# A change to a kernel

A Trainium2 kernel in Tile. Each change is traced through the code before it is run; then its result is given, and at the end why.

## The inputs

From the reference program:

~~~python
D_MODEL = 1024
BATCH = 1
SEQ = 256
DEPTH = 2
CHUNK = 64
N_A_LAYERS = DEPTH // 2
N_B_LAYERS = DEPTH - N_A_LAYERS
A_HEADS = 8
A_HEAD_K = 128
A_HEAD_V = 128
A_QK_WIDTH = A_HEADS * A_HEAD_K
A_V_WIDTH = A_HEADS * A_HEAD_V
A_CONV = 4
A_CONV_WIDTH = 2 * A_QK_WIDTH + A_V_WIDTH
A_IN_WIDTH = 2 * A_QK_WIDTH + 2 * A_V_WIDTH + 2 * A_HEADS
B_HEADS = 16
B_HEAD_DIM = 64
B_WIDTH = B_HEADS * B_HEAD_DIM
LEFT_CHUNKS = 8
BAND = (LEFT_CHUNKS + 1) * CHUNK
REL_CLIP = 256
FFN_DIM = 2816
FFN_CONV = 3
EPS = 1e-6
NEG_INF = -1e30
DEPTH_2 = 1
CTX_LEN = 256
GRID_W = 64
RET_HEADS = 4
RET_DK = 128
RET_DV = 128
RET_CHUNK = 128
RET_W = RET_HEADS * RET_DV
RET_SCALE = RET_DK ** -0.5
ATT_HEADS = 8
ATT_KV_HEADS = 2
ATT_GROUP = ATT_HEADS // ATT_KV_HEADS
ATT_HD = 64
ATT_W = ATT_HEADS * ATT_HD
ATT_SCALE = ATT_HD ** -0.5
Q_BLOCK = 128
MIX_W = RET_W + ATT_W
D_FF = 4 * D_MODEL
ROPE_BASE = 10000.0
RQ_OFF = 0
RK_OFF = RQ_OFF + RET_HEADS * RET_DK
RG_OFF = RV_OFF + RET_W
def setup_inputs(seed=0):
    out = dict(first_inputs(seed))
    for name, value in second_inputs(seed + 1).items():
        if name != "x":
            out[name + "_2"] = value
    return out
def setup_inputs(seed=0):
    import zlib
    import numpy as np
    out = dict(_drawn_inputs(seed))
    spreads = {}
    factors = {'a_out_norm': 4.377,
     'kv_norm': 8.0,
     'b_norm': 8.0,
     'b_rel_bias': 4.945,
     'f_norm': 2.922,
     'f_conv_b': 5.925,
     'final_norm': 2.784,
     'norm1_g_2': 8.0,
     'norm2_g_2': 8.0,
     'ret_gn_g_2': 8.0,
     'q_norm_g_2': 8.0,
     'k_norm_g_2': 8.0,
     'final_norm_g_2': 2.738}
    for name, (base, spread) in spreads.items():
        noise = np.random.default_rng([zlib.crc32(name.encode()), seed]).standard_normal(out[name].shape)
        drawn = base * np.exp(spread * noise) if base else spread * noise
        out[name] = jnp.asarray(drawn.astype(out[name].dtype))
    for name, factor in factors.items():
        out[name] = (out[name] * factor).astype(out[name].dtype)
    return out
~~~

## The kernel

This version passes the check below. Parts that the changes do not touch are left out, as marked.

~~~python
from contextlib import ExitStack, contextmanager
import numpy as np
import concourse.bass as bass
import concourse.tile as tile
from concourse import bacc, mybir
from concourse._compat import with_exitstack
from concourse.bass_utils import run_bass_kernel_spmd
F32 = mybir.dt.float32
F32R = mybir.dt.float32r
AF = mybir.ActivationFunctionType
ALU = mybir.AluOpType
AX = mybir.AxisListType
PSUM = bass.MemoryType.PSUM
S = 256
D = 1024
KD = 8
FF = 2816
KF = 22
FF2 = 4096
EPS = 1e-6
NVW = 1
XGN = (4, 3, 4)
PARTS = 4
KROLE = "rp:a,kp:z,kk:p,kq:p,vp:a"
# ... lines 25 to 31 stand in the diff
_off = 0
for _n, _w in [("gains", 72), ("a_conv", 96), ("a_on", 1), ("A_log", 8), ("ba_bias", 1), ("ba_sgn", 1),
               ("f_conv0", 132), ("f_conv1", 132), ("f_b0", 44), ("f_b1", 44), ("b_mod", 48),
               ("gn", 4), ("qg", 64), ("kg", 64), ("rate", 8)]:
    COLS[_n] = (_off, _w)
    _off += _w
NPAR = _off
NPAR0 = COLS["f_conv0"][0]
CMAT = ["tri", "suf", "maskM", "maskA", "lo16"]
def const_mats():
# ... lines 42 to 49 left out
    return np.ascontiguousarray(np.concatenate([m[n] for n in CMAT], axis=1))
def rope_consts():
# ... lines 52 to 58 left out
    aa = np.concatenate([row[:, None] * af, col[:, None] * af], axis=-1)
# ... lines 60 to 63 left out
    tab = np.concatenate(out, axis=-1)
    return np.ascontiguousarray(tab.reshape(2, 128, 384).transpose(1, 0, 2))
# ... lines 66 to 75 left out
def prep(x, a_norm, a_w_in, a_conv, a_A_log, a_dt_bias, a_out_norm, a_w_out, kv_norm, w_kv, b_norm,
# ... lines 77 to 91 left out
    parts = [col(a_norm[0]), col(f_norm[0]), col(f_norm[1]), col(kv_norm), col(b_norm[0]),
# ... lines 93 to 96 left out
    d["par"] = np.ascontiguousarray(np.concatenate(parts, axis=1))
    d["cm"] = const_mats()
    d["ident"] = np.eye(128, dtype=np.float32)
    d["rope"] = rope_consts()
# ... lines 101 to 104 left out
    d["w_a"] = units(np.concatenate([w[:, 1024:2048], w[:, 0:1024], w[:, 2048:4096]], axis=1), 256)
    d["w_ba"] = units(w[:, 4096:4112], 16)[0]
    d["w_ao"] = units(a_w_out[0], 256)
    for l in range(2):
        u = f_w_up[l].reshape(D, 2, KF, 128).transpose(0, 2, 1, 3).reshape(D, 2 * FF)
# ... lines 110 to 127 left out
    d["w_mod"] = np.ascontiguousarray(w_mod_2[0].T).reshape(48, 128, D)
# ... lines 129 to 131 left out
    aq = w[:, 2048:2560].reshape(D, 2, 4, 64).transpose(0, 2, 1, 3).reshape(D, 512)
    d["w_in2"] = units(np.concatenate([w[:, :2048], aq, w[:, 2560:]], axis=1), 256)
    wo = w_out_2[0]
    ao = wo[512:].reshape(2, 4, 64, D).transpose(1, 0, 2, 3).reshape(512, D)
    d["w_o2"] = units(np.concatenate([wo[:512], ao], axis=0), 256)
# ... lines 137 to 141 left out
def tile_kernel(ctx: ExitStack, tc: tile.TileContext, I: dict, out: bass.AP):
    nc = tc.nc
    V, A, T, G = nc.vector, nc.scalar, nc.tensor, nc.gpsimd
    tables = {AF.Silu: "silu_and_others", AF.Exp: "natural_log_exp_and_others",
# ... lines 146 to 150 left out
    def act(out, in_, func, **kw):
        def chain(i):
            if state["last"] is not None:
                tc.add_manual_dep(i.ins, state["last"].name, mybir.DependencyInfo(
                    mybir.DependencyClass.NoSync, mybir.DependencyReason.DATA), reason="table sets")
            state["last"] = i.ins
        name = tables.get(func)
        if name and name != state["set"]:
            chain(A.preload_act_table_set(name))
            state["set"] = name
        i = A.activation(out, in_, func, **kw)
        if name:
            chain(i)
        return i
    cst = ctx.enter_context(tc.tile_pool(name="cst", bufs=1))
    rawp = ctx.enter_context(tc.tile_pool(name="rawp", bufs=3))
    hip = ctx.enter_context(tc.tile_pool(name="hip", bufs=3))
    lop = ctx.enter_context(tc.tile_pool(name="lop", bufs=3))
    hp = ctx.enter_context(tc.tile_pool(name="hp", bufs=1))
    tp = ctx.enter_context(tc.tile_pool(name="tp", bufs=2))
    cur = {}
    pspool = ctx.enter_context(tc.tile_pool(name="ps", bufs=1, space=PSUM))
    used = {b: b for b in range(8)}
    def bank(role):
        b = min(cur["banks"][role], key=used.get)
        used[b] = max(used.values()) + 1
        return f"b{b}"
    def roles(**num):
        free = sorted(used, key=used.get)
        cur["banks"], cur["roles"] = {}, {}
        for role, (n, names) in num.items():
            cur["banks"][role], free = free[:n], free[n:]
            cur["roles"].update({name: role for name in names})
    def axp(shape, name="ax"):
        return pspool.tile(shape, F32, name=name, tag=bank(cur["roles"][name]))
    def mmp(name="mm"):
        return axp([128, 2, S], name)
# ... lines 188 to 191 left out
    def pc(name, i=0, n=1):
        o = COLS[name][0] + i
        return par0[:, o:o + n] if o < NPAR0 else par[:, o - NPAR0:o - NPAR0 + n]
# ... lines 195 to 198 left out
    G.memset(ones, 1.0)
    epst = cst.tile([128, 1], F32, name="epst", tag="epst")
    G.memset(epst, EPS)
    modp = ctx.enter_context(tc.tile_pool(name="modp", bufs=1))
    mod = modp.tile([128, 48], F32, name="mod", tag="mod")
    modc = modp.tile([128, 16], F32, name="modc", tag="modc")
    ident = modp.tile([128, 128], F32, name="ident", tag="ident")
    def bc_mid(ap, n):
        return ap.unsqueeze(1).to_broadcast([ap.shape[0], n, ap.shape[1]])
    def wload(src, kt, c, parts=1, before=None, dve=False, site=None):
        pool = min(POOLS.get(site, 0), kt)
        raw = rawp.tile([128, kt, c], F32, name="raw", tag="raw")
        hi = hip.tile([128, kt, c], F32R, name="whi", tag="whi")
        lo = lop.tile([128, kt, c], F32R, name="wlo", tag="wlo")
        for i in range(parts):
            ks = slice(i * kt // parts, (i + 1) * kt // parts)
            if before:
                before(i)
            nc.sync.dma_start(out=raw[:, ks], in_=src.rearrange("p (k c) -> p k c", k=kt)[:, ks])
            (V.tensor_copy if dve else A.copy)(hi[:, ks], raw[:, ks])
            cut = (i + 1) * kt // parts - (pool // parts)
            for E, a, b in ((V, i * kt // parts, cut), (G, cut, (i + 1) * kt // parts)):
                if a < b:
                    cur["lo"] = E.tensor_tensor(out=lo[:, a:b], in0=raw[:, a:b], in1=hi[:, a:b], op=ALU.subtract)
        return hi, lo
    def mm3(ps, lh, ll, rh, rl, first, last):
        T.matmul(ps, lh, rh, start=first, stop=False)
        T.matmul(ps, lh, rl, start=False, stop=False)
        T.matmul(ps, ll, rh, start=False, stop=last)
    def proj_T(w, x, kt=KD, c=256):
        (wh, wl), (xh, xl) = w, x
        ps = mmp()
        for j in range(c // 128):
            for k in range(kt):
                cs = slice(j * 128, j * 128 + 128)
# ... lines 234 to 236 left out
    def steps_T(w, x, ps, c=256):
        (wh, wl), (xh, xl) = w, x
        for j in range(c // 128):
            for k in range(KD):
                cs = slice(j * 128, j * 128 + 128)
                mm3(ps[:, j, :], wh[:, k, cs], wl[:, k, cs], xh[:, k, :], xl[:, k, :],
                    k == 0, k == KD - 1)
                if j + 1 < c // 128 or k + 1 < KD:
                    yield
    def steps_N(w, x, ps):
        (wh, wl), (xh, xl) = w, x
        for t in range(2):
            ts = slice(t * 128, t * 128 + 128)
            for k in range(KD):
                T.matmul(ps[:, t, :], xh[:, k, ts], wh[:, k, :], start=k == 0, stop=False)
                T.matmul(ps[:, t, :], xh[:, k, ts], wl[:, k, :], start=False, stop=False)
                T.matmul(ps[:, t, :], xl[:, k, ts], wh[:, k, :], start=False, stop=k == KD - 1)
                if not t or k + 1 < KD:
                    yield
    def proj_first(w, x, n=S):
        (wh, wl), (xh, xl) = w, x
        pj = [mmp().rearrange("p a b -> p (a b)")[:, 0:n] for _ in range(2)]
        for k in range(KD):
            for j in range(2):
                cs = slice(j * 128, j * 128 + 128)
                mm3(pj[j], wh[:, k, cs], wl[:, k, cs], xh[:, k, :], xl[:, k, :], k == 0, k == KD - 1)
        return pj
    def proj_N(w, x):
        (wh, wl), (xh, xl) = w, x
        ps = mmp()
        for t in range(2):
            ts = slice(t * 128, t * 128 + 128)
            for k in range(KD):
                T.matmul(ps[:, t, :], xh[:, k, ts], wh[:, k, :], start=k == 0, stop=False)
                T.matmul(ps[:, t, :], xh[:, k, ts], wl[:, k, :], start=False, stop=False)
                T.matmul(ps[:, t, :], xl[:, k, ts], wh[:, k, :], start=False, stop=k == KD - 1)
        return ps
    def sumsq_add(acc, src, first, scale=None):
        n = src.shape[1]
        dst = acc if first else tp.tile([128, 2, S], F32, name="sq", tag="sq")[:, 0:n]
        if scale is None:
            act(dst, src, AF.Square)
# ... lines 279 to 283 left out
    def rstd_of(ps, n, shape, tag="rstd", bufs=1, pool=None, late=False):
        y = tp.tile(shape, F32, name="ry", tag="ry" + tag, bufs=bufs)
        act(y, ps, AF.Ln, bias=epst, scale=1.0 / n)
        act(y, y, AF.Exp, scale=-0.5)
# ... lines 288 to 295 left out
        V.scalar_tensor_tensor(out=t, in0=ps, scalar=n * EPS, in1=t, op0=ALU.add, op1=ALU.mult)
        V.tensor_scalar(out=t, in0=t, scalar1=-0.5 / n, scalar2=1.5, op0=ALU.mult, op1=ALU.add)
        V.tensor_tensor(out=t, in0=t, in1=y, op=ALU.mult)
        return t
    def fold(acc):
        V.tensor_tensor(out=acc[:, 0, :], in0=acc[:, 0, :], in1=acc[:, 1, :], op=ALU.add)
    def sumsq_last(acc, src, j, scale=None):
# ... lines 303 to 306 left out
        ps = axp([128, S], name)
# ... lines 308 to 355 left out
            (G if p < POOLS.get("X" + gname, 0) else V).tensor_tensor(out=xl[:, 2 * p:2 * p + 2, :], in0=xn, in1=xh[:, 2 * p:2 * p + 2, :],
                            op=ALU.subtract)
        return xh, xl
    def residual(h, u, ps, gate, js=(0, 1)):
# ... lines 360 to 376 left out
    def out_start(wname, x):
        w = wload(I[wname][0], KD, 256, site=f"{wname}0")
        pj = [mmp(), mmp()]
        seen = []
        def feed(*ks):
            for k in ks:
                seen.append(k)
                for j in range(2):
                    cs = slice(j * 128, j * 128 + 128)
                    mm3(pj[j][:, j, :], w[0][:, k, cs], w[1][:, k, cs], x[0][:, k, :], x[1][:, k, :],
                        len(seen) == 1, len(seen) == KD)
            return pj
        return feed
# ... lines 390 to 408 left out
    def delta(h):
# ... lines 410 to 413 left out
        with tc.tile_pool(name="dr", bufs=1, space=bass.MemoryType.DRAM) as dr, \
                tc.tile_pool(name="ph0", bufs=1) as ph, tc.tile_pool(name="ph0b", bufs=2) as pb:
# ... lines 416 to 446 left out
            sm = [128, 2, 16]
# ... lines 448 to 521 left out
            Xa = ph.tile([64, 16, 64], F32, name="X", tag="X")
# ... lines 523 to 560 left out
            def tokens(u):
# ... lines 562 to 566 left out
                for j in range(2):
                    for c in range(2):
                        hd = 2 * u + j
# ... lines 570 to 575 left out
                for j in range(2):
                    hd = 2 * u + j
# ... lines 578 to 585 left out
            def system(hg, c):
# ... lines 587 to 591 left out
                for hh in range(4):
                    hd = hg * 4 + hh
# ... lines 594 to 600 left out
                tri_ = ph.tile([128, 16, 16], F32, name="T", tag="bar")
# ... lines 602 to 647 left out
            def upper16():
                pp = axp(blk, "pp")
# ... lines 650 to 666 left out
            def upper32():
                pp = axp(blk, "pp")
# ... lines 669 to 680 left out
            def upper64(c):
                pp = axp([64, 8, 64], "pp")
# ... lines 683 to 685 left out
            def value(u):
# ... lines 687 to 694 left out
                for j in range(2):
                    for c in range(2):
                        hd = 2 * u + j
# ... lines 698 to 700 left out
            def chain(name, f, hg, dst, eng=A.copy):
                ps = axp(kv4, name)
                for hh in range(4):
                    ops = f(hh, 4 * hg + hh)
# ... lines 705 to 760 left out
    def conv_ffn(h, acc, xg, l, nxt, also, also_up, done=None):
        roles(mm=(7, ("mm",)), a=(1, ("ax",)))
        with tc.tile_pool(name=f"pf{l}", bufs=1) as ph, tc.tile_pool(name=f"pf{l}b", bufs=2) as pb:
# ... lines 764 to 768 left out
            for c in range(KF):
# ... lines 770 to 774 left out
                for j in range(2):
                    ch = j * KF + c
                    act(y[:, j, :], ps[:, j, :], AF.Identity, scale=pc(f"f_conv{l}", 88 + ch),
                                 bias=pc(f"f_b{l}", ch))
# ... lines 779 to 782 left out
                sg = pb.tile([128, S], F32, name="fsg", tag="fsg")
# ... lines 784 to 791 left out
    def down(wname, kt, x, h, gate=None, nxt=None, also=None, done=None):
        if not done:
            xg = xg_tiles() if nxt is not None else None
            acc = tp.tile([128, 2, S], F32, name="acc", tag="acc", bufs=1)
        xh, xl = x
        for u in range(4):
            pj = [mmp(), mmp()] if u in (0, 3) else [mmp()] * 2
            for i in range(4):
                j, b = (i // 2, i % 2) if u else (i % 2, i // 2)
                wh, wl = wload(I[wname][2 * (2 * u + j) + b], kt, 128, site=f"{wname}{4 * u + i}")
# ... lines 802 to 814 left out
    def chunk_attention(h, acc, xg):
        roles(mm=(3, ("mm",)), s=(2, ("sp",)), p=(2, ("pp",)), o=(1, ("op", "ax")))
        with tc.tile_pool(name="pa", bufs=1) as ph, tc.tile_pool(name="pab", bufs=2) as pb:
            ps0 = proj_first(wload(I["w_k"][0], KD, 256, site="k0"), xg)
            rstd = rstd_fin(acc)
            rcol = ph.tile([128, 2], F32, name="rcol", tag="rcol")
            rps = axp([128, 2])
# ... lines 822 to 828 left out
            vt = ph.tile([128, 2, D], F32, name="vt", tag="vt")
            oh = ph.tile([128, KD, S], F32R, name="oh", tag="oh")
            ol = ph.tile([128, KD, S], F32R, name="ol", tag="ol")
            for j in range(2):
                V.tensor_tensor(out=kT[:, j, :], in0=ps0[j], in1=rstd, op=ALU.mult)
            def key(u):
                ps = mmp()
                yield from steps_T(wload(I["w_k"][u], KD, 256, site=f"k{u}"), xg, ps)
                for j in range(2):
                    V.tensor_tensor(out=kT[:, 2 * u + j, :], in0=ps[:, j, :], in1=rstd, op=ALU.mult)
                yield
            def query(u):
                ps = mmp()
                yield from steps_T(wload(I["w_q"][u], KD, 256, site=f"q{u}"), xq, ps)
                A.copy(qT[:, 2 * u:2 * u + 2, :], ps)
                yield
            def value(u):
                ps = mmp()
                yield from steps_N(wload(I["w_v"][u], KD, 256, site=f"v{u}"), xg, ps)
                for t in range(2):
                    act(vt[:, t, 256 * u:256 * u + 256], ps[:, t, :], AF.Identity, scale=rcol[:, t:t + 1])
                yield
            def products():
                for step in L1UNITS.split()[1:]:
                    yield from {"K": key, "Q": query, "V": value}[step[0]](int(step[1]))
            stream = products()
            def fill(n):
                for _ in range(n):
                    next(stream, None)
            es = [slice(0, 64), slice(64, 128)]
            prob = {}
            def scores(cn):
                rb = pb.tile([128, 2, 384], F32, name="rb", tag="rb")
                nc.sync.dma_start(out=rb, in_=I["rb"][:, 2 * cn:2 * cn + 2, :])
                sps = [axp([128, 384], "sp") for _ in range(2)]
                for q, n in ((0, 128), (128, 256)):
                    for e, pr in enumerate(es):
                        T.matmul(sps[e][:, q:q + n], qT[pr, cn, q:q + 128], kT[pr, cn, 0:n],
                                 start=True, stop=True)
                prob[cn] = []
                for e in range(2):
                    s = pb.tile([128, 384], F32, name="s", tag="s", bufs=4)
                    V.scalar_tensor_tensor(out=s, in0=sps[e], scalar=0.125, in1=rb[:, e, :],
                                           op0=ALU.mult, op1=ALU.add)
                    mx = pb.tile([128, 2], F32, name="mx", tag="mx", bufs=4)
                    sm = pb.tile([128, 2], F32, name="sm", tag="sm", bufs=4)
                    for i, c in enumerate((slice(0, 128), slice(128, 384))):
                        V.tensor_reduce(out=mx[:, i:i + 1], in_=s[:, c], axis=AX.X, op=ALU.max, negate=True)
                        act(s[:, c], s[:, c], AF.Exp, bias=mx[:, i:i + 1], accum_out=sm[:, i:i + 1])
                    V.reciprocal(sm, sm)
                    for i, c in enumerate((slice(0, 128), slice(128, 384))):
                        V.tensor_scalar(out=s[:, c], in0=s[:, c], scalar1=sm[:, i:i + 1], scalar2=None,
                                        op0=ALU.mult)
                    prob[cn].append(s)
            pts = {}
            def transposed(cn):
                pts[cn] = []
                for e in range(2):
                    pp = axp([128, 384], "pp")
                    for j in range(3):
                        T.transpose(pp[:, 128 * j:128 * j + 128], prob[cn][e][:, 128 * j:128 * j + 128], ident)
                    pt = pb.tile([128, 384], F32, name="pt", tag=f"pt{e}")
                    A.copy(pt, pp)
                    pts[cn].append(pt)
            def weighted(cn):
                op = axp([128, S], "op")
                for q, t, c, first, last in ((0, 0, 0, True, True), (128, 0, 128, True, False),
                                             (128, 1, 256, False, True)):
                    for e, pr in enumerate(es):
                        vc = slice(cn * 128 + 64 * e, cn * 128 + 64 * e + 64)
                        T.matmul(op[pr, q:q + 128], vt[:, t, vc], pts[cn][e][:, c:c + 128],
                                 start=first, stop=last)
                A.copy(oh[:, cn, :], op)
                V.tensor_tensor(out=ol[:, cn, :], in0=op, in1=oh[:, cn, :], op=ALU.subtract)
            with tc.manual_schedule(engines={mybir.EngineType.PE}):
                fill(70)
                feed = None
                for n in range(8):
                    scores(n)
                    if n == 7:
                        feed = out_start("w_bo", (oh, ol))
                        feed(0, 1, 2, 3, 4)
                    else:
                        fill(5)
                    if n:
                        transposed(n - 1)
                        feed(5) if feed else fill(4)
                        weighted(n - 1)
                    else:
                        fill(4)
                    if n < 7:
                        fill(7)
                transposed(7)
                feed(6)
                weighted(7)
                first = feed(7)
            return out_residual("w_bo", (oh, ol), h, nxt=gain("f_norm1", 0, 8), first=first)
    def modulation(pool, cb, order):
        raws = []
        def load(j):
            raw = pool.tile([128, D], F32, name="mraw", tag="mraw", bufs=3)
            i = nc.sync.dma_start(out=raw, in_=I["w_mod"][j])
            if cur["lo"] is not None:
                after(i, cur["lo"])
            raws.append(raw)
        for j in order[:2]:
            load(j)
        for n, j in enumerate(order):
            lo = cur["lo"]
            if j < 16:
                junk = tp.tile([128, D], mybir.dt.bfloat16, name="junk", tag="sq")
                after(V.scalar_tensor_tensor(out=junk, in0=raws[n], scalar=1.0, in1=cb["cc"], op0=ALU.mult,
                                             op1=ALU.mult, accum_out=modc[:, j:j + 1]), lo)
            after(V.scalar_tensor_tensor(out=raws[n], in0=raws[n], scalar=1.0, in1=cb["c"], op0=ALU.mult,
                                         op1=ALU.mult, accum_out=mod[:, j:j + 1]), lo)
            if n + 2 < len(order):
                load(order[n + 2])
            yield
    def bg(n):
        for _ in range(n):
            next(cur["bg"], None)
    def mod_gain(pool, gname, m, i):
        gm = pool.tile([128, 8], F32, name="gm", tag="gm" + gname + str(i))
        V.scalar_tensor_tensor(out=gm, in0=m[:, 8 * i:8 * i + 8], scalar=1.0, in1=gain(gname, 0, 8),
                               op0=ALU.add, op1=ALU.mult)
        return gm
    cx = {}
    def context_split(ph):
        cT = ph.tile([128, KD, S], F32, name="cT", tag="xh")
        nc.sync.dma_start(out=cT, in_=I["ctxT"])
        V.tensor_tensor(out=modc, in0=modc, in1=pc("b_mod", 0, 16), op=ALU.add)
# ... lines 960 to 963 left out
        cx["x"] = split_mod(xg_tiles(), cT, rstd_fin(acc), mod_gain(ph, "norm1", modc, 1), modc)
    def context(ph):
        cx["kT"] = ph.tile([128, 4, S], F32, name="ckT", tag="ckT")
        cx["v"] = ph.tile([128, 2, 512], F32, name="cv", tag="ckv")
        cx["kall"] = ph.tile([128, 512], F32, name="kall", tag="kall")
        cx["vall"] = ph.tile([128, 4, 128], F32, name="vall", tag="vall")
    def tok_transpose(dst, src, n, name="tt"):
        ps = axp([128, n, S], name)
        for j in range(n):
            for t in range(2):
                T.transpose(ps[:, j, t * 128:t * 128 + 128], src[:, t, j * 128:j * 128 + 128], ident)
        A.copy(dst, ps)
    def head_rstd(pool, ps, n, tag):
# ... lines 977 to 979 left out
        V.tensor_reduce(out=ss, in_=sq.rearrange("p t (n d) -> p t n d", d=64), axis=AX.X, op=ALU.add)
        return rstd_of(ss, 64, [128, 2, n], "h" + tag)
    def rope(pool, ps, cos, sin, n, d, r=None):
        hf = d // 2
        x = ps.rearrange("p t (n d) -> p t n d", d=d)
        shp = [128, 2, n, d]
        if r is not None:
            xr = tp.tile(shp, F32, name="xr", tag="xn")
            V.tensor_tensor(out=xr, in0=x, in1=r.unsqueeze(3).to_broadcast(shp), op=ALU.mult)
            x = xr
        o = pool.tile([128, 2, n * d], F32, name="rot", tag="rot", bufs=2)
        o4 = o.rearrange("p t (n d) -> p t n d", d=d)
        V.tensor_tensor(out=o4, in0=x, in1=cos.unsqueeze(2).to_broadcast(shp), op=ALU.mult)
        b = tp.tile(shp, F32, name="rb", tag="sq")
        hs = [128, 2, n, hf]
        V.tensor_tensor(out=b[:, :, :, 0:hf], in0=x[:, :, :, hf:d],
                        in1=sin[:, :, 0:hf].unsqueeze(2).to_broadcast(hs), op=ALU.mult)
        V.tensor_tensor(out=b[:, :, :, hf:d], in0=x[:, :, :, 0:hf],
                        in1=sin[:, :, hf:d].unsqueeze(2).to_broadcast(hs), op=ALU.mult)
        V.tensor_tensor(out=o4, in0=o4, in1=b, op=ALU.add)
        return o
    def second(h, accs, mx):
        with tc.tile_pool(name="pt", bufs=1) as ph, tc.tile_pool(name="ptb", bufs=2) as pb:
            roles(mm=(2, ("mm",)), t=(1, ("tt", "ax")), s=(2, ("sp", "rs")), p=(2, ("pp", "ro", "rt")),
                  o=(1, ("op",)))
            rp = ph.tile([128, 2, 384], F32, name="rope", tag="rope")
            nc.sync.dma_start(out=rp, in_=I["rope"])
            rcos, rsin, acos, asin = (rp[:, :, 0:128], rp[:, :, 128:256], rp[:, :, 256:320],
# ... lines 1008 to 1013 left out
            r2 = rstd_of(ms, D, [128, S], pool=ph)
# ... lines 1015 to 1017 left out
            x2 = [mx.tile([128, KD, S + 2], F32R, name=n, tag=n) for n in ("x2h", "x2l")]
# ... lines 1019 to 1022 left out
            for u in range(2):
                ps = proj_N(wload(I["w_in2"][2 + u], KD, 256, site=f"c{2 + u}"), cx["x"])
                k = pb.tile([128, 2, 256], F32, name="ck", tag="rot")
                A.copy(k, ps)
                tok_transpose(cx["kT"][:, 2 * u:2 * u + 2, :], k, 2)
            for u in range(2):
                ps = proj_N(wload(I["w_in2"][4 + u], KD, 256, site=f"c{4 + u}"), cx["x"])
                A.copy(cx["v"][:, :, 256 * u:256 * u + 256], ps)
            ps = proj_N(wload(I["w_in2"][10], KD, 256, site="c10"), cx["x"])
            A.copy(cx["vall"][:, 0:2, :], ps[:, :, 128:256])
            r = head_rstd(ph, ps[:, :, 0:128], 2, "k")
            kc = pb.tile([128, 2, 2, 64], F32, name="kc", tag="rot")
            V.tensor_tensor(out=kc, in0=ps[:, :, 0:128].rearrange("p t (n d) -> p t n d", d=64),
                            in1=r.unsqueeze(3).to_broadcast([128, 2, 2, 64]), op=ALU.mult)
            kg4 = pc("kg", 0, 64).unsqueeze(1).to_broadcast([128, 4, 64])
            V.tensor_tensor(out=kc.rearrange("p t n d -> p (t n) d"),
                            in0=kc.rearrange("p t n d -> p (t n) d"), in1=kg4, op=ALU.mult)
# ... lines 1040 to 1051 stand in the diff
            y = ph.tile([128, 8], F32, name="lgy", tag="lgy")
            u1 = ph.tile([128, 8], F32, name="lgu", tag="lgu")
            act(y, pc("rate", 0, 8), AF.Exp)
            V.tensor_scalar(out=u1, in0=y, scalar1=-1.0, scalar2=1.0, op0=ALU.mult, op1=ALU.add)
            V.scalar_tensor_tensor(out=y, in0=u1, scalar=-1.0, in1=y, op0=ALU.add, op1=ALU.add)
            act(lg, u1, AF.Ln)
            V.reciprocal(u1, u1)
            V.tensor_tensor(out=y, in0=y, in1=u1, op=ALU.mult)
            V.tensor_tensor(out=lg, in0=lg, in1=y, op=ALU.subtract)
            lns = ph.tile([128, 1], F32, name="lns", tag="lns")
            G.memset(lns, float(np.log(128.0 ** -0.5)))
            nlg = ph.tile([128, 8], F32, name="nlg", tag="nlg")
            V.tensor_scalar(out=nlg, in0=lg, scalar1=-1.0, scalar2=None, op0=ALU.mult)
            lgc = ph.tile([128, 8], F32, name="lgc", tag="lgc")
            V.tensor_scalar(out=lgc, in0=lg, scalar1=256.0, scalar2=float(np.log(128.0 ** -0.5)),
                            op0=ALU.mult, op1=ALU.add)
            rqT = ph.tile([128, 4, S], F32, name="rqT", tag="rqT")
            rkT = ph.tile([128, 4, S], F32, name="rkT", tag="rkT")
            rv = ph.tile([128, 2, 512], F32, name="rv", tag="rv")
            sg = ph.tile([128, 2, 512], F32, name="sg", tag="sg")
            aqT = ph.tile([128, 4, S], F32, name="aqT", tag="aqT")
# ... lines 1073 to 1100 stand in the diff
                gl = pb.tile(c2, F32, name="gl", tag="gl")
                gx = pb.tile(c2, F32, name="gx", tag="gx")
                gt = tp.tile(c2, F32, name="gt", tag="xn")
                act(gt, ds[:, 1], AF.Identity, scale=gb)
                V.scalar_tensor_tensor(out=gl, in0=ds[:, 0], scalar=gf, in1=gt, op0=ALU.mult, op1=ALU.add)
                act(gl, gl, AF.Exp, bias=lns)
                for j in range(2):
                    dj = gl[:, j, 128 * j:128 * j + 128]
                    V.scalar_tensor_tensor(out=dj, in0=ident, scalar=128.0 ** -0.5, in1=dj,
                                           op0=ALU.mult, op1=ALU.add)
                gt = tp.tile(c2, F32, name="gt", tag="xn")
                act(gx, ds[:, 2], AF.Exp, scale=gf, bias=lgc[:, hd:hd + 1])
# ... lines 1113 to 1119 stand in the diff
                    rs = axp(c2, "rs")
                    for j in range(2):
# ... lines 1122 to 1127 stand in the diff
                    for j in range(4):
                        vv = cx["v"][:, j, vc] if j < 2 else rv[:, j - 2, vc]
                        T.matmul(ro[:, t, :], sT[:, j, 128 * t:128 * t + 128], vv,
                                 start=j == 0, stop=j == 3)
                mu = pb.tile([128, 2], F32, name="mu", tag="mu")
                V.tensor_reduce(out=mu, in_=ro, axis=AX.X, op=ALU.add)
                V.tensor_scalar(out=mu, in0=mu, scalar1=-1.0 / 128, scalar2=None, op0=ALU.mult)
                oc = pb.tile([128, 2, 128], F32, name="oc", tag="oc")
                os_ = tp.tile([128, 2, 128], F32, name="os", tag="sq")
                va = pb.tile([128, 2], F32, name="va", tag="va")
                for t in range(2):
                    act(oc[:, t, :], ro[:, t, :], AF.Identity, bias=mu[:, t:t + 1])
                    act(os_[:, t, :], oc[:, t, :], AF.Square, accum_out=va[:, t:t + 1])
                r = rstd_of(va, 128, [128, 2], "g", bufs=2)
# ... lines 1142 to 1195 stand in the diff
            V.tensor_tensor(out=x2[1][:, :, S:S + 2], in0=sh, in1=x2[0][:, :, S:S + 2], op=ALU.subtract)
            h, acc, _ = out_residual("w_o2", (oh, ol), h, mod[:, 16:24], gm2, [t[:, :, 0:S] for t in x2], first)
            return h, acc, x2, gm2
    def mlp(h, acc, xg, gm2):
        roles(mm=(7, ("mm",)), a=(1, ("ax",)))
        with tc.tile_pool(name="pm", bufs=1) as ph:
            pj = proj_first(wload(I["w_f1"][0], KD, 256, site="f10"), xg, S + 2)
            rstd = rstd_fin(acc)
# ... lines 1204 to 1206 left out
            for u in range(16):
                us = slice(2 * u, 2 * u + 2)
                r = tp.tile([128, 2, S], F32, name="rl", tag="sq")
                if u < XGN[2]:
                    if u:
                        pj = proj_first(wload(I["w_f1"][u], KD, 256, site=f"f1{u}"), xg, S + 2)
                    for j in range(2):
                        b = ph.tile([128, 1], F32, name="shb", tag="shb", bufs=2)
                        V.tensor_copy(b, pj[j][:, S:S + 1])
                        V.tensor_tensor(out=r[:, j, :], in0=pj[j][:, 0:S], in1=rstd, op=ALU.mult)
                        act(r[:, j, :], r[:, j, :], AF.Relu, bias=b)
                else:
                    act(r, proj_T(wload(I["w_f1"][u], KD, 256, site=f"f1{u}"), x), AF.Relu)
                act(r, r, AF.Square)
                A.copy(hh_[:, us, :], r)
                V.tensor_tensor(out=hl_[:, us, :], in0=r, in1=hh_[:, us, :], op=ALU.subtract)
            def done(k0, n):
                ks = slice(k0, k0 + n)
# ... lines 1225 to 1230 left out
                for k in range(k0, k0 + n):
                    act(h[:, k, :], h[:, k, :], AF.Identity, scale=gain("final2", k))
            acc = tp.tile([128, 2, S], F32, name="acc", tag="acc", bufs=1)
            down("w_f2", 16, (hh_, hl_), h, mod[:, 40:48], done=done)
            ss = axp([128, S])
            for i in range(2):
                T.matmul(ss, ones, acc[:, i, :], start=i == 0, stop=i == 1)
            rstd = rstd_of(ss, D, [128, S], late=True)
            for p in range(4):
                us = slice(2 * p, 2 * p + 2)
                (G if p == 1 else V).tensor_tensor(out=h[:, us, :], in0=h[:, us, :], in1=bc_mid(rstd, 2), op=ALU.mult)
                nc.sync.dma_start(out=out[:, us, :], in_=h[:, us, :])
    h, acc, xg = delta(h)
    with tc.tile_pool(name="macc", bufs=1) as mp:
        cb = {}
        for n in ("c", "cc"):
            cb[n] = mp.tile([128, D], F32, name=n + "b", tag=n + "b")
            nc.sync.dma_start(out=cb[n], in_=I[n + "b"])
            act(cb[n], cb[n], AF.Silu)
        cur["bg"] = modulation(mp, cb, [*range(16, 32), *range(0, 9), *range(32, 44), *range(9, 16), *range(44, 48)])
# ... lines 1251 to 1253 left out
        nx = ctx.enter_context(tc.tile_pool(name="nx", bufs=1, side="right"))
        accs = [p.tile([128, 2, S], F32, name="acc", tag="acc", bufs=1) for p in (tp, nx)]
# ... lines 1256 to 1259 left out
                    sumsq_add(a, hs, k0 == 0, g)
                else:
                    sumsq_last(a, hs, k0 % 2, g)
        conv_ffn(h, acc, xg, 1, None,
                             lambda ph, i: context_split(ph) if i == 9 else bg(i < 7 or i > 11),
                             lambda i: bg(4 < i < 17), done)
        V.tensor_tensor(out=mod, in0=mod, in1=pc("b_mod", 0, 48), op=ALU.add)
    with tc.tile_pool(name="mx", bufs=1) as mx:
# ... lines 1268 to 1274 stand in the diff
    with tile.TileContext(nc) as tc:
        tile_kernel(tc, I, o)
    return nc
def kernel(**inputs):
    d = prep(**{k: np.asarray(v) for k, v in inputs.items()})
    nc = build(d, (128, KD, S))
    r = run_bass_kernel_spmd(nc, [d], core_ids=[0])
    o = r.results[0]["out_0_dram"]
    return np.ascontiguousarray(o.transpose(2, 1, 0)).reshape(1, S, D)
~~~

## The check

Each version is built for the chip and then run in the instruction-level simulator with its race detector on. The run must end, and the outputs must be finite and agree with the reference within bounds. A version can fail by a data race, a semaphore race, a deadlock, NaN or inf, wrong values, a read of memory that it has not written, or a refusal by the build. The simulator fills memory that was never written with NaN and refuses most reads of bytes that still belong to an earlier tile. Tile gives a tile its slot at its first write; tiles of one tag take their slots in the order in which the code first writes them, while other ready work may be reordered; a deadlock over slots is found when the kernel is built.

## Change 1, to the kernel above

~~~diff
--- before.py
+++ after.py
@@ -25,7 +25,9 @@
 LORDER = "K0 T0 K1 D01 D00 K2 X T1 T2 D10 D11 K3 T3 B M00 M10 M01 M11 I Q0 Q1 Q2 Q3 J C0 V2 C1 W L1 V0 U1 V1 L3 V3 U3 L6 G0 U6 G1 G3 S0 S3 S1 u0 w0 G2 s0 u1 o0 w1 s1 v0 v1 p0 S2 N00 N01 o1 p1 O0 N10 N11 O1"
 L1UNITS = "K0 V0 K1 Q0 V1 Q1 K2 Q2 V2 K3 Q3 V3"
 POOLS = {}
-ORDER = "D0 K0 G0 V1 K1 G1 KV K2 D1 V0 R0 D2 Q0 R1 K3 A10 A11 D3 A00 A01 Q1 R2 R3 A20 A21 A30 A31 F01234567"
+UNITS2 = "K2 V0 G0 Q1 K1 K3 V1 G1"
+WAIT2 = 9
+JOBS2 = "A00 A01 A10 A11 R0 R1 N A20 A21 A30 A31 R2 R3"
 GAINS = ["a_norm", "f_norm0", "f_norm1", "kv_norm", "b_norm", "final_norm",
          "norm1", "norm2", "final2"]
 COLS = {}
@@ -1040,12 +1042,14 @@
             tok_transpose(cx["kall"][:, 0:256].unsqueeze(1), kc.rearrange("p t n d -> p t (n d)"), 1)
             qtab = ph.tile([128, 2, 2, 64], F32, name="qtab", tag="qtab")
             ktab = ph.tile([128, 2, 2, 64], F32, name="ktab", tag="ktab")
-            for tab, gn in ((qtab, "qg"), (ktab, "kg")):
+            qg8 = ph.tile([128, 64], F32, name="qg8", tag="qg8")
+            V.tensor_scalar(out=qg8, in0=pc("qg", 0, 64), scalar1=0.125, scalar2=None, op0=ALU.mult)
+            for tab, gt in ((qtab, qg8), (ktab, pc("kg", 0, 64))):
                 for o in (0, 32):
                     V.tensor_tensor(out=tab[:, 0, :, o:o + 32], in0=acos[:, :, o:o + 32],
-                                    in1=bc_mid(pc(gn, o, 32), 2), op=ALU.mult)
+                                    in1=bc_mid(gt[:, o:o + 32], 2), op=ALU.mult)
                     V.tensor_tensor(out=tab[:, 1, :, o:o + 32], in0=asin[:, :, o:o + 32],
-                                    in1=bc_mid(pc(gn, 32 - o, 32), 2), op=ALU.mult)
+                                    in1=bc_mid(gt[:, 32 - o:64 - o], 2), op=ALU.mult)
             ds = ph.tile([128, 3, 2, S], F32, name="ds", tag="ds")
             nc.sync.dma_start(out=ds, in_=I["dist"])
             lg = ph.tile([128, 8], F32, name="lg", tag="lg")
@@ -1073,28 +1077,40 @@
             oh = xgp.tile([128, KD, S], F32R, name="oh", tag="xgh")
             ol = xgp.tile([128, KD, S], F32R, name="ol", tag="xgl")
             c2 = [128, 2, S]
+            later = []
+            def unit(c, name):
+                ps = mmp()
+                yield from steps_N(wload(I["w_in2"][c], KD, 256, site=f"i{c}"), x, ps)
+                cur["ps"] = ps
             def ret_qk(u):
-                ps = proj_N(wload(I["w_in2"][u], KD, 256, site=f"i{u}"), x)
-                o = rope(pb, ps, rcos, rsin, 2, 128)
+                yield from unit(u, "K")
+                o = rope(pb, cur["ps"], rcos, rsin, 2, 128)
                 dst = rkT if u >= 2 else rqT
-                tok_transpose(dst[:, 2 * (u % 2):2 * (u % 2) + 2, :], o, 2)
+                later.append([WAIT2, lambda: tok_transpose(dst[:, 2 * (u % 2):2 * (u % 2) + 2, :], o, 2)])
+                yield
             def ret_v(u):
-                ps = proj_N(wload(I["w_in2"][4 + u], KD, 256, site=f"i{4 + u}"), x)
-                A.copy(rv[:, :, 256 * u:256 * u + 256], ps)
+                yield from unit(4 + u, "V")
+                A.copy(rv[:, :, 256 * u:256 * u + 256], cur["ps"])
+                yield
             def ret_gate(u):
-                ps = proj_N(wload(I["w_in2"][6 + u], KD, 256, site=f"i{6 + u}"), x)
-                act(sg[:, :, 256 * u:256 * u + 256], ps, AF.Silu)
+                yield from unit(6 + u, "G")
+                act(sg[:, :, 256 * u:256 * u + 256], cur["ps"], AF.Silu)
+                yield
             def att_kv():
-                ps = proj_N(wload(I["w_in2"][10], KD, 256, site="i10"), x)
+                yield from unit(10, "KV")
+                ps = cur["ps"]
                 A.copy(cx["vall"][:, 2:4, :], ps[:, :, 128:256])
                 r = head_rstd(ph, ps[:, :, 0:128], 2, "k")
                 o = rope(pb, ps[:, :, 0:128], ktab[:, 0], ktab[:, 1], 2, 64, r)
-                tok_transpose(cx["kall"][:, 256:512].unsqueeze(1), o, 1)
+                later.append([WAIT2, lambda: tok_transpose(cx["kall"][:, 256:512].unsqueeze(1), o, 1)])
+                yield
             def att_q(u):
-                ps = proj_N(wload(I["w_in2"][8 + u], KD, 256, site=f"i{8 + u}"), x)
+                yield from unit(8 + u, "Q")
+                ps = cur["ps"]
                 r = head_rstd(ph, ps, 4, "q")
                 o = rope(pb, ps, qtab[:, 0], qtab[:, 1], 4, 64, r)
-                tok_transpose(aqT[:, 2 * u:2 * u + 2, :], o, 2)
+                later.append([WAIT2, lambda: tok_transpose(aqT[:, 2 * u:2 * u + 2, :], o, 2)])
+                yield
             dec = {}
             def ret_decay(hd):
                 gf, gb = lg[:, hd:hd + 1], lg[:, 4 + hd:5 + hd]
@@ -1113,7 +1129,8 @@
                 act(gt, ds[:, 2], AF.Exp, scale=nlg[:, 4 + hd:5 + hd], bias=lgc[:, 4 + hd:5 + hd])
                 (G if POOLS.get(f"gx{hd}") else V).tensor_tensor(out=gx, in0=gx, in1=gt, op=ALU.add)
                 dec[hd] = gl, gx
-            def retention(hd):
+            ret = {}
+            def ret_scores(hd):
                 gl, gx = dec[hd]
                 sT = pb.tile([128, 4, S], F32, name="sT", tag="sT", bufs=1)
                 for b, (kT, gg) in enumerate(((cx["kT"], gx), (rkT, gl))):
@@ -1122,6 +1139,9 @@
                         T.matmul(rs[:, j, :], kT[:, hd, 128 * j:128 * j + 128], rqT[:, hd, :],
                                  start=True, stop=True)
                     V.tensor_tensor(out=sT[:, 2 * b:2 * b + 2, :], in0=rs, in1=gg, op=ALU.mult)
+                ret[hd] = sT
+            def ret_sum(hd):
+                sT = ret[hd]
                 ro = axp([128, 2, 128], "ro")
                 vc = slice(128 * hd, 128 * hd + 128)
                 for t in range(2):
@@ -1142,54 +1162,98 @@
                 for t in range(2):
                     V.scalar_tensor_tensor(out=oc[:, t, :], in0=oc[:, t, :], scalar=r[:, t:t + 1],
                                            in1=sg[:, t, vc], op0=ALU.mult, op1=ALU.mult)
+                ret[hd] = oc
+            def ret_end(hd):
+                oc = ret[hd]
                 rt = axp([128, S], "rt")
                 for t in range(2):
                     T.transpose(rt[:, 128 * t:128 * t + 128], oc[:, t, :], ident)
                 act(oh[:, hd, :], rt, AF.Identity, scale=pc("gn", hd))
                 V.scalar_tensor_tensor(out=ol[:, hd, :], in0=rt, scalar=pc("gn", hd), in1=oh[:, hd, :],
                                        op0=ALU.mult, op1=ALU.subtract)
-            ops = {}
-            def attention(pr, t):
+            ops, prob, pts = {}, {}, {}
+            es = [slice(0, 64), slice(64, 128)]
+            def att_scores(pr, t):
+                sps = [axp([128, 512], "sp") for _ in range(2)]
+                for e in range(2):
+                    T.matmul(sps[e], aqT[es[e], pr, 128 * t:128 * t + 128], cx["kall"][es[e], :],
+                             start=True, stop=True)
+                prob[pr, t] = []
+                for e in range(2):
+                    mx = pb.tile([128, 1], F32, name="mx2", tag="mx2", bufs=4)
+                    V.tensor_reduce(out=mx, in_=sps[e], axis=AX.X, op=ALU.max, negate=True)
+                    s = pb.tile([128, 512], F32, name="s2", tag="s2", bufs=4)
+                    sm = pb.tile([128, 1], F32, name="sm2", tag="sm2", bufs=4)
+                    act(s, sps[e], AF.Exp, bias=mx, accum_out=sm)
+                    V.reciprocal(sm, sm)
+                    V.tensor_scalar(out=s, in0=s, scalar1=sm, scalar2=None, op0=ALU.mult)
+                    prob[pr, t].append(s)
+            def att_turn(pr, t):
+                pts[pr, t] = []
+                for e in range(2):
+                    pp = axp([128, 4, 128], "pp")
+                    for j in range(4):
+                        T.transpose(pp[:, j, :], prob[pr, t][e][:, 128 * j:128 * j + 128], ident)
+                    pt = pb.tile([128, 4, 128], F32, name="pt2", tag=f"pt2{e}")
+                    A.copy(pt, pp)
+                    pts[pr, t].append(pt)
+            def att_sum(pr, t):
                 if not t:
                     ops[pr] = axp([128, S], "op")
                 op = ops[pr]
-                pts = []
-                for e in range(2):
-                    es = slice(64 * e, 64 * e + 64)
-                    sp = axp([128, 512], "sp")
-                    T.matmul(sp, aqT[es, pr, 128 * t:128 * t + 128], cx["kall"][es, :],
-                             start=True, stop=True)
-                    mx = pb.tile([128, 1], F32, name="mx2", tag="mx2", bufs=4)
-                    V.tensor_reduce(out=mx, in_=sp, axis=AX.X, op=ALU.max)
-                    V.tensor_scalar(out=mx, in0=mx, scalar1=-0.125, scalar2=None, op0=ALU.mult)
-                    s = pb.tile([128, 512], F32, name="s2", tag="s2", bufs=3)
-                    sm = pb.tile([128, 1], F32, name="sm2", tag="sm2", bufs=4)
-                    act(s, sp, AF.Exp, bias=mx, scale=0.125, accum_out=sm)
-                    V.reciprocal(sm, sm)
-                    V.tensor_scalar(out=s, in0=s, scalar1=sm, scalar2=None, op0=ALU.mult)
-                    pp = axp([128, 4, 128], "pp")
-                    for j in range(4):
-                        T.transpose(pp[:, j, :], s[:, 128 * j:128 * j + 128], ident)
-                    pt = pb.tile([128, 4, 128], F32, name="pt2", tag=f"pt2{e}")
-                    A.copy(pt, pp)
-                    pts.append(pt)
                 for j in range(4):
                     for e in range(2):
-                        es = slice(64 * e, 64 * e + 64)
-                        T.matmul(op[es, 128 * t:128 * t + 128], cx["vall"][:, j, es], pts[e][:, j, :],
-                                 start=j == 0, stop=j == 3)
+                        T.matmul(op[es[e], 128 * t:128 * t + 128], cx["vall"][:, j, es[e]],
+                                 pts[pr, t][e][:, j, :], start=j == 0, stop=j == 3)
                 if t:
                     A.copy(oh[:, 4 + pr, :], op)
                     V.tensor_tensor(out=ol[:, 4 + pr, :], in0=op, in1=oh[:, 4 + pr, :], op=ALU.subtract)
             gm2 = mod_gain(mx, "norm2", mod, 4)
-            feed = None
-            run = {"D": ret_decay, "G": ret_gate, "K": ret_qk, "V": ret_v, "Q": att_q, "R": retention, "A": attention}
-            for step in ORDER.split():
-                if step[0] == "F":
-                    feed = feed or out_start("w_o2", (oh, ol))
-                    first = feed(*[int(c) for c in step[1:]])
-                else:
-                    att_kv() if step == "KV" else run[step[0]](*[int(c) for c in step[1:]])
+            def products():
+                for step in ["KV", "Q0", "K0", *UNITS2.split()]:
+                    if step == "KV":
+                        yield from att_kv()
+                    else:
+                        yield from {"K": ret_qk, "V": ret_v, "G": ret_gate, "Q": att_q}[step[0]](int(step[1]))
+            stream = products()
+            def settle():
+                for d in list(later):
+                    d[0] -= 1
+                    if d[0] <= 0:
+                        later.remove(d)
+                        d[1]()
+            def fill(n):
+                for _ in range(n):
+                    next(stream, None)
+                    settle()
+            parts = {"A": (att_scores, att_turn, att_sum), "R": (ret_scores, ret_sum, ret_end)}
+            jobs = JOBS2.split()
+            def part(i, p):
+                if 0 <= i < len(jobs) and jobs[i] != "N":
+                    parts[jobs[i][0]][p](*[int(c) for c in jobs[i][1:]])
+            ret_decay(0)
+            with tc.manual_schedule(engines={mybir.EngineType.PE}):
+                fill(48)
+                feed = None
+                for i in range(len(jobs) + 2):
+                    if i in (1, 8, 9):
+                        ret_decay({1: 1, 8: 2, 9: 3}[i])
+                    part(i, 0)
+                    if i < len(jobs):
+                        fill(4)
+                    else:
+                        feed = feed or out_start("w_o2", (oh, ol))
+                        first = feed(*((4, 5) if i == len(jobs) else (6, 7)))
+                    part(i - 1, 1)
+                    if i < len(jobs):
+                        fill(3)
+                    else:
+                        first = feed(*((0, 1) if i == len(jobs) else (2,)))
+                    part(i - 2, 2) if i > 1 and jobs[i - 2][0] == "R" else None
+                    part(i - 1, 2) if i and i <= len(jobs) and jobs[i - 1][0] == "A" else None
+                    if i < len(jobs):
+                        fill(4)
+                first = feed(3)
             x2 = [mx.tile([128, KD, S + 2], F32R, name=n, tag=n) for n in ("x2h", "x2l")]
             sh = mod[:, 24:32].unsqueeze(2).to_broadcast([128, KD, 2])
             A.copy(x2[0][:, :, S:S + 2], sh)
@@ -1268,7 +1332,7 @@
         h, acc, xg, gm2 = second(h, accs, mx)
         mlp(h, acc, xg, gm2)
 def build(d, out_shape):
-    nc = bacc.Bacc("TRN2", target_bir_lowering=False, num_devices=1)
+    nc = bacc.Bacc("TRN2", target_bir_lowering=False, num_devices=1, dynamic_dma_scratch_size=1024)
     I = {k: nc.dram_tensor(k, v.shape, mybir.dt.from_np(v.dtype), kind="ExternalInput").ap()
          for k, v in d.items()}
     o = nc.dram_tensor("out_0_dram", out_shape, F32, kind="ExternalOutput").ap()
~~~

### Trace

1. Hunks in order.
 - H1: `ORDER` goes; `UNITS2`, `WAIT2 = 9` and `JOBS2` (13 entries) come.
 - H2: new tile `qg8` [128,64]; `qtab` is built from 0.125·qg, `ktab` from `pc("kg", 0, 64)`.
 - H3: units become generators through `steps_N`; their transposes go into `later`.
 - H4: `retention` splits into `ret_scores`, `ret_sum`, `ret_end`; `sT` keeps `bufs=1`.
 - H5: `attention` splits into three; `s2` goes from 3 to 4 bufs; the Exp scale and separate negation go; a job pipeline runs under `manual_schedule` for PE.
 - H6: `dynamic_dma_scratch_size=1024`.

2. H2 values. For o=0 the second slice is `gt[:, 32:64]`, for o=32 it is `gt[:, 0:32]`; the old `pc(gn, 32 - o, 32)` names the same columns. `qg8` is written by VectorE before both reads. Scores carry 0.125 through q, since the RMS factor and rotation are linear. `negate=True` on the max supplies -max as bias, and `act(s, sps[e], AF.Exp, bias=mx, ...)` has scale 1. The old form was exp(0.125·s - 0.125·max); the new is equal, and 0.125 is a power of two. `gt` here is a local of `second`; `ret_decay` has its own. Closed.

3. Step count of a unit. `steps_N` runs 16 (t,k) pairs and yields on all but the last, so 15 yields; the unit adds one more after its evacuation: 16 `next` calls. Eleven units (KV, Q0, K0 and eight of `UNITS2`) take 176. Fills are 48 + 13·(4+3+4) = 191. The stream is exhausted, so every unit is emitted.

4. Deferred transposes. An entry is appended during a step, and `settle()` of that same step lowers 9 to 8; it fires 8 steps later. Ends are KV 16, Q0 32, K0 48, K2 64, V0 80, G0 96, Q1 112, K1 128, K3 144, V1 160, G1 176. Transposes fire at KV 24, Q0 40, K0 56, K2 72, Q1 120, K1 136, K3 152. Could a lambda see another unit's `o` or `dst`? Each generator call has its own frame. Could `rot` (2 bufs) be overrun? Each transpose is emitted before the next unit's rope, so at most one old `rot` is pending.

5. Is every operand written before its consumer in code? At the start of job i, 48+11i steps are done.
 - A00 (i=0, 48): `aqT` pairs 0 and 1 at 40, `kall[:, 256:512]` at 24, `vall[:, 2:4]` at 16. The context halves are earlier in code.
 - R0 scores (i=4, 92): `rqT` at 56, `rkT` at 72. Its sum at i=5 after 4 fills (107): `rv` at 80, `sg` at 96.
 - A20 (i=7, 125): Q1's transpose at 120. This margin is only five steps, but it holds.
 - R2 scores (i=11, 169): K1 at 136, K3 at 152. Its sum at i=12 after 4 (184): V1 at 160, G1 at 176.
 - Decays: head 0 before the loop, 1 at i=1, 2 at i=8, 3 at i=9, each before its scores.

 No consumer precedes its producer.

6. PSUM banks under PE program order. `mm` has two banks: a unit holds one for its 16 steps, and the next takes the other. `out_start` takes both at i=13, when the stream is finished. `sp` takes two banks per job, emptied by reduce and Exp. `pp`, `ro`, `rt` share two banks, and no later matmul reopens an old tile there. `op` has one bank: A00/A01 finish it before A10 asks, and likewise A20/A21 and A30/A31. The t=1 group's `start` clears bits only after the t=0 group in the same columns' bank is complete; e=0 and e=1 lie in different quadrants, which the Trainium skill's PSUM page makes independent regions. Two row-tile score matmuls go to separate `sp` tiles, hence separate banks. Closed.

7. `sT` with one buffer. At i=5, `ret_scores(1)` writes a new `sT` in code before `ret_sum(0)` reads the old one. Does this lock? PE order is: four `rs` matmuls for head 1 into the two `s` banks, `fill(4)`, then `ret_sum(0)`. The `rs` matmuls do not need `sT`; rs(0)'s banks were emptied by the earlier `V.tensor_tensor`. Only the VectorE write of the new `sT` waits for `ret_sum(0)`'s matmuls. Those need `sT` of head 0, `rv`, `cx["v"]`, and a `p` bank, none of which depends on the new `sT`. The four fills are steps 104 to 107, inside Q1 (97 to 112): no new weight load, no transpose.
 Even with VectorE held in code order at that write, PE reaches `ret_sum(0)`. For R2/R3 at i=12 the fills are steps 181 to 184, past the end, so nothing stands between. R1 and R2 are not adjacent. Slot release comes after all accesses of a tile, so the old data is not overwritten. No cycle.

8. Other slots. `s2`, `mx2`, `sm2` with 4: job i takes two while job i-1 keeps its two `s2` until its turn; i-2 is already transposed. `oc` with 2: sum(1) takes the second, and `ret_end(0)` follows in the same trip. `gl`/`gx` with 2: head 2's decay at i=8 follows the code's last read of head 0 at i=4; head 3's at i=9 follows head 1's at i=5. `pt2` has two per half, consumed in the same trip. The table-set chain on ScalarE follows code order, as PE does, and step 7's one inversion has no ACT instruction inside its loop.

9. `oh`/`ol` use tags `xgh`/`xgl`, first written at i=2 while units still read `x` to step 176. If `x` lived there, the `op` bank would stay blocked and PE would stop. The definition of `x` is left out, but `x2` with tags `x2h`/`x2l` is allocated where those omitted lines stand, ahead of the context projections, and again after the jobs. That fits `x` living in `x2h`/`x2l`, with `xgh` held only by the context's `cx["x"]`, read last at c10. The later `x2` is then written after all unit reads in code.

10. Output feed. i=13: `feed(4, 5)`, `ret_sum(3)`, `feed(0, 1)`, `ret_end(2)`. i=14: `feed(6, 7)`, `feed(2)`, `ret_end(3)`; then `feed(3)`. All eight k are fed once, start at the first, stop at the eighth, and each `oh` slice is written before its feed. `ret_end(2)` precedes `feed(2)`. `part(12, 2)` at i=14 is R3; `N` is skipped by `part`. Closed.

11. Scratch and space. One more `s2` slot adds 2 KiB and `qg8` 256 bytes per partition; the scratch falls from the SBUF page's 16 KiB, if the argument is bytes per partition. The skill ties that scratch to SWDGE; every DMA printed is `nc.sync`, so HWDGE. DMAs in omitted lines cannot be checked. The total cannot be formed, and growth is less than the relief.

12. Weighing. No fault was established. The riskiest new access is the second `sT` written ahead of `ret_sum(0)`; it closes because the `rs` matmuls need only the two `s` banks and `ret_sum(0)` follows them on PE without needing the new tile. What remains is the omitted home of `x` and unseen DMA issuers. The forecast is a pass.

Verdict before the run: it passes the check (chance of passing: 86 in 100).

### Result

The version passed the check.

## Why change 1 passed

A near version read memory that it had not written, or went out of bounds:

~~~text
RuntimeError: Attempt to read data for sbuf tensor sg_8777 (id: 840) accessed memory that's potentially conflicting with
  - hidh_6106 (line 769, id: 570)
~~~

From that version to this one:

~~~diff
--- before.py
+++ after.py
@@ -26,7 +26,7 @@
 L1UNITS = "K0 V0 K1 Q0 V1 Q1 K2 Q2 V2 K3 Q3 V3"
 POOLS = {}
-UNITS2 = "K2 V0 Q1 G0 K1 K3 V1 G1"
+UNITS2 = "K2 V0 G0 Q1 K1 K3 V1 G1"
 WAIT2 = 9
-JOBS2 = "A00 A01 A10 A11 R0 R1 A20 A21 A30 A31 R2 R3"
+JOBS2 = "A00 A01 A10 A11 R0 R1 N A20 A21 A30 A31 R2 R3"
 GAINS = ["a_norm", "f_norm0", "f_norm1", "kv_norm", "b_norm", "final_norm",
          "norm1", "norm2", "final2"]
@@ -1230,5 +1230,5 @@
             jobs = JOBS2.split()
             def part(i, p):
-                if 0 <= i < len(jobs):
+                if 0 <= i < len(jobs) and jobs[i] != "N":
                     parts[jobs[i][0]][p](*[int(c) for c in jobs[i][1:]])
             ret_decay(0)
@@ -1237,6 +1237,6 @@
                 feed = None
                 for i in range(len(jobs) + 2):
-                    if i in (1, 7, 8):
-                        ret_decay({1: 1, 7: 2, 8: 3}[i])
+                    if i in (1, 8, 9):
+                        ret_decay({1: 1, 8: 2, 9: 3}[i])
                     part(i, 0)
                     if i < len(jobs):
~~~

The tight place is `sg`. G0 and G1 write its halves through `act(sg[:, :, 256 * u:256 * u + 256], cur["ps"], AF.Silu)`; `ret_sum` reads them as `in1=sg[:, t, vc]`. Nothing makes a read wait for a write issued later in the code, so emission order must be right.

Each unit takes 16 stream steps. With `"K2 V0 G0 Q1 K1 K3 V1 G1"`, G0 ends at step 96 and `ret_sum(0)` comes at 48 + 55 + 4 = 107. G1 ends at 176 and `ret_sum(2)`, pushed one trip later by `N`, comes at 48 + 132 + 4 = 184.

In the near version G0 stood after Q1 and ended at 112, past the same 107. Without `N`, `ret_sum(2)` came at 48 + 121 + 4 = 173, before 176. Both read part of `sg` ahead of its write. The message names an `sg` read over bytes of `hidh`; the reader is likely `ret_sum(0)`, the earlier one.

`N` also pays for the swap: Q1's transpose moves from 104 to 120, and A20 moves from 114 to 125. The guard `jobs[i] != "N"` lets the empty trip run its fills. The deciding rule, writer emitted before reader, comes from the code; the message shows its breach.

The trace in hindsight. The forecast was right. Step 5 decided it: `sg` at 96 and 176 against reads at 107 and 184, recounted and correct; it also caught the five steps between Q1's transpose and A20. Step 8 is false in "step 7's one inversion": step 7 itself treats two, R0/R1 and R2/R3. Step 12 ranks the second `sT` as riskiest, while the near run broke on `sg`, which step 5 had closed. Step 9 rests on left-out lines for where `x` lives, and step 11 on a guess about the scratch and unseen DMA issuers. The pass settles these doubts for the build and the simulator only; the chip is not run.

To carry over. When straight-line units become a stream advanced by counted fills, compute for every tile the step at which its last needed part is written and the step of its first read, and recount all of them after any swap of units or jobs.
